# A change to a kernel

A Trainium2 kernel in raw Bass. Each change is traced through the code before it is run; then its result is given, and at the end why.

## The inputs

From the reference program:

~~~python
D_MODEL = 1024
BATCH = 1
SEQ = 128
DEPTH = 2
DEC_BATCH = 1
DEC_SEQ = 512
PAST_LEN = 128
GRID_W = 64
N_MIXERS = 2
N_DA = (DEPTH + 1) // 2
N_MLA = DEPTH // 2
DA_HEADS = 8
DA_HEAD_DIM = 64
DA_V_DIM = 2 * DA_HEAD_DIM
MLA_HEADS = 16
MLA_Q_LORA = 512
MLA_KV_LORA = 256
MLA_NOPE = 64
MLA_ROPE = 32
MLA_QK_DIM = MLA_NOPE + MLA_ROPE
MLA_V_DIM = 64
PEER_HEADS = 8
PEER_N_KEYS = 128
PEER_N_EXPERTS = PEER_N_KEYS * PEER_N_KEYS
PEER_KEY_DIM = 256
PEER_HALF = PEER_KEY_DIM // 2
PEER_TOPK = 16
Q_BLOCK = 128
TOK_BLOCK = 128
ROPE_BASE = 10000.0
EPS = 1e-6
kernel_name = "hybrid_diffattn_mla_peer_prefix_dit_step"
~~~

The reference program's inputs, by name, type and shape:

~~~text
x_prompt: float32 [1, 128, 1024]
x_sample: float32 [1, 512, 1024]
cache_da_k: float32 [1, 1, 128, 16, 64]
cache_da_v: float32 [1, 1, 128, 8, 128]
cache_mla_ckv: float32 [1, 1, 128, 256]
cache_mla_kpe: float32 [1, 1, 128, 32]
c: float32 [1, 1024]
c_ctx: float32 [1024]
norm1: float32 [2, 1024]
norm2: float32 [2, 1024]
ada_w: float32 [2, 1024, 6144]
ada_b: float32 [2, 6144]
da_wq: float32 [1, 1024, 1024]
da_wk: float32 [1, 1024, 1024]
da_wv: float32 [1, 1024, 1024]
da_wo: float32 [1, 1024, 1024]
da_q_norm: float32 [1, 64]
da_k_norm: float32 [1, 64]
da_lq1: float32 [1, 64]
da_lk1: float32 [1, 64]
da_lq2: float32 [1, 64]
da_lk2: float32 [1, 64]
da_subln: float32 [1, 128]
mla_wdq: float32 [1, 1024, 512]
mla_qa_norm: float32 [1, 512]
mla_wuq: float32 [1, 512, 1536]
mla_wdkv: float32 [1, 1024, 288]
mla_kv_norm: float32 [1, 256]
mla_wukv: float32 [1, 256, 2048]
mla_q_norm: float32 [1, 96]
mla_k_norm: float32 [1, 96]
mla_wo: float32 [1, 1024, 1024]
peer_wq: float32 [2, 1024, 2048]
peer_keys: float32 [2, 8, 2, 128, 128]
peer_u: float32 [2, 16384, 1024]
peer_v: float32 [2, 16384, 1024]
~~~

## The kernel

This version passes the check below. Parts that the changes do not touch are left out, as marked.

~~~python
from contextlib import ExitStack
import numpy as np
import concourse.bass as bass
from concourse import mybir
F32 = mybir.dt.float32
F32R = mybir.dt.float32r
U32 = mybir.dt.uint32
ALU = mybir.AluOpType
ACT = mybir.ActivationFunctionType
AX = mybir.AxisListType.X
P = 128
D = 1024
DC = D // P
TS, TP, TC = 512, 128, 128
T = TS + TP
TK = T + TC
SEG = ((0, 0, TS), (1, TS, T))
EPS = 1e-6
HDA, DDA, VDA = 8, 64, 128
HM, DN, DR, DV = 16, 64, 32, 64
DQ = DN + DR
GH = HM // 2
# ... lines 23 to 28 left out
TB = T // P
# ... lines 30 to 32 left out
GSLOTS = 6
NEG = -3.0e38
SLOTS = 3
N_FIRST, N_MID, N_LATE = 4, 16, 24
J_WQ, J_WK, J_WV, J_WO0 = 4, 6, 8, 10
# ... lines 38 to 40 left out
def mixed(nc, cst, inp, outs, g_dram, x_dram):
    es = ExitStack()
    sems = {}
    def sem(name):
        if name not in sems:
            sems[name] = es.enter_context(nc.semaphore(name))
        return sems[name]
    def sb(stack, name, shape, dt=F32):
        return stack.enter_context(nc.sbuf_tensor(name, shape, dt))
    xT = sb(es, "xT", [P, DC, T])
    hT = sb(es, "hT", [P, DC, T])
# ... lines 52 to 54 left out
    c_silu = sb(es, "c_silu", [P, DC, 2])
    norms = sb(es, "norms", [P, 4, DC])
    gains = sb(es, "gains", [P, 16])
    lam = sb(es, "lam", [P, 8])
    consts = sb(es, "consts", [P, 4, P])
# ... lines 60 to 65 stand in the diff
    ps = es.enter_context(nc.psum_tensor("ps", [P, 8, 512], F32))
    ones, ident, rot_da, rot_pe = (consts[:, k, :] for k in range(4))
    def bank2(b, n=T, p=P):
        return ps[0:p, b:b + 2, :].rearrange("p a n -> p (a n)")[:, 0:n]
    def product(e, out, lhsT, rhs, start, stop):
        n = rhs.shape[-1]
        e.matmul(out[:, 0:512], lhsT, rhs[:, 0:512], start=start, stop=stop)
        return e.matmul(out[:, 512:n], lhsT, rhs[:, 512:n], start=start, stop=stop)
    def chunk_in(e, j):
        e.wait_ge(sem(f"chunk_in{j % SLOTS}"), 16 * (j // SLOTS + 1))
    def load_chunk(sp, ring, j, read):
        if j - SLOTS in read:
            sp.wait_ge(*read[j - SLOTS])
        sp.dma_start(ring[:, j % SLOTS, :], inp["wts"][j]).then_inc(sem(f"chunk_in{j % SLOTS}"), 16)
    def mod_column(pe, out, w, nb):
        for dc in range(DC):
# ... lines 82 to 90 left out
    def modulation(ring, lam_in, indT):
        with nc.Block() as block:
# ... lines 93 to 101 left out
                sp.dma_start(indT[:], inp["indT"]).then_inc(sem("inputs_in"), 16)
# ... lines 103 to 105 left out
            def _(pe):
                pe.wait_ge(sem("silu"), 1)
                for j in range(N_FIRST):
                    chunk_in(pe, j)
                    w = ring[:, j % SLOTS, :].rearrange("p (c n) -> p c n", c=DC)
                    for nb in range(4):
                        mm = mod_column(pe, ps[:, 4, (4 * j + nb) * 2:(4 * j + nb) * 2 + 2], w, nb)
                    mm.then_inc(sem("ada_mm"), 1)
            @block.scalar
            def _(act):
                act.wait_ge(sem("c_in"), 16)
                act.activation(c_silu[:], c_in[:], ACT.Silu).then_inc(sem("silu"), 1)
                act.wait_ge(sem("mod_v"), 4)
                act.activation(lam[:, 0:2], lam[:, 0:2], ACT.Exp).then_inc(sem("silu"), 1)
            @block.vector
            def _(v):
                v.memset(eps[:], EPS)
                s = sem("mod_v")
# ... lines 124 to 136 left out
                add_bias(v, 0, 0, 4 * N_FIRST, ps[:, 4, 0:8 * N_FIRST]).then_inc(s, 1)
                v.wait_ge(s, 8)
                scale_norm(v, 0, 0).then_inc(s, 1)
    def norm(l, half, sq):
        n = f"norm{half}_"
        with nc.Block() as block:
            @block.scalar
            def _(act):
                for k in range(DC):
                    act.activation(sq[:, k, :], xT[:, k, :], ACT.Square).then_inc(sem(n + "sq"), 1)
                act.wait_ge(sem(n + "mm"), 1)
                act.activation(sq[:, 0, :], bank2(0), ACT.Sqrt, bias=eps[:], scale=1.0 / D).then_inc(sem(n + "sd"), 1)
                for k in range(DC):
                    for c, a, b in SEG:
                        act.wait_ge(sem(n + "v"), 1 + 2 * k + c + 1)
                        act.activation(hT[:, k, a:b], hT[:, k, a:b], ACT.Identity,
                                       bias=mod[:, l, 24 * half + k, c:c + 1])
            @block.tensor
            def _(pe):
                for k in range(DC):
                    pe.wait_ge(sem(n + "sq"), k + 1)
                    mm = product(pe, bank2(0), ones, sq[:, k, :], k == 0, k == DC - 1)
                mm.then_inc(sem(n + "mm"), 1)
            @block.vector
            def _(v):
                v.wait_ge(sem(n + "sd"), 1)
                v.reciprocal(sq[:, 1, :], sq[:, 0, :]).then_inc(sem(n + "v"), 1)
                v.wait_ge(sem(n + "v"), 1)
                for k in range(DC):
                    for c, a, b in SEG:
# ... lines 167 to 175 stand in the diff
                sp.dma_start(cos[:], inp["cos_da"]).then_inc(sem("da_in"), 16)
                sp.dma_start(sin[:], inp["sin_da"]).then_inc(sem("da_in"), 16)
                sp.dma_start(V[:, 5, :], inp["cache_v"]).then_inc(sem("da_in"), 16)
                sp.dma_start(kT[:, :, T:TK], inp["cache_k"]).then_inc(sem("da_in"), 16)
                read = {J_WQ + c: (sem("qk_mm"), 4 * (c + 1)) for c in range(4)}
                read |= {J_WV + c: (sem("v_mm"), 5 * (c + 1)) for c in range(2)}
                for j in range(J_WQ, J_WV + 2):
# ... lines 183 to 208 stand in the diff
                        chunk_in(pe, j)
                    if i >= 2:
                        pe.wait_ge(sem("qk_a"), 2 * (i - 1))
                    w = ring[:, j % SLOTS, :].rearrange("p (c n) -> p c n", c=DC)
                    for dc in range(DC):
                        mm = product(pe, bank2(2 * (i % 2)), w[:, dc, (i % 4) * P:(i % 4 + 1) * P], hT[:, dc, :],
                                     dc == 0, dc == DC - 1)
# ... lines 216 to 250 stand in the diff
                    which, nb = divmod(i, 8)
                    act.wait_ge(sem("qk_mm"), i + 1)
                    act.activation((qT, kT)[which][:, nb, 0:T], bank2(2 * (i % 2)), ACT.Identity,
                                   scale=gains[:, which:which + 1]).then_inc(sem("qk_a"), 1)
# ... lines 255 to 268 stand in the diff
                    if m >= 2:
                        pool.wait_ge(sem("ad_acc"), 2 * DC * (m - 1))
# ... lines 271 to 278 stand in the diff
                        v.wait_ge(sem("ad_sum"), m - 1)
                    for dc in range(DC):
                        for c in range(2):
                            a, by = acc[m % 2][:, c, :], c_silu[:, dc, c:c + 1]
                            if dc == 0:
                                v.tensor_scalar(a, w[:, dc, :], by, None, ALU.mult).then_inc(s, 1)
# ... lines 285 to 327 stand in the diff
                    hd, qb = items[w]
                    for c in range(2):
                        q = qT[64 * c:64 * c + 64, hd, qb * P:(qb + 1) * P]
                        k = kT[64 * c:64 * c + 64, hd, :]
                        if w:
                            pe.wait_ge(sem("da_exp"), 2 * (w - 1) + c + 1)
                        if qb < 4:
                            pe.matmul(ps[:, 2 * c, :], q, k[:, 0:TS], start=True, stop=True)
                            mm = pe.matmul(ps[:, 2 * c + 1, 0:TC], q, k[:, T:TK], start=True, stop=True)
                        else:
                            mm = pe.matmul(ps[:, 2 * c, 0:TP], q, k[:, TS:T], start=True, stop=True)
                        mm.then_inc(sem("da_s"), 1)
# ... lines 340 to 350 stand in the diff
                    blocks = (0, 1, 2, 3, 5) if qb < 4 else (4,)
                    pe.wait_ge(sem("da_pT"), w + 1)
                    if w >= 2:
                        pe.wait_ge(sem("da_o"), w - 1)
                    for k, kb in enumerate(blocks):
# ... lines 356 to 399 stand in the diff
                    act.wait_ge(sem("da_t"), w + 1)
                    if w >= 2:
                        act.wait_ge(sem("da_pv"), w - 1)
                    act.copy(pT[:, w % 2, 0:n], bank2(4, n)).then_inc(sem("da_pT"), 1)
                def results(w):
# ... lines 405 to 417 stand in the diff
            def _(act):
                for h in range(HDA):
                    if h >= 2:
                        act.wait_ge(sem("sub_mm"), h - 1)
                    act.activation(scr[:, 1 + h % 2, :], oT[:, h, :], ACT.Square).then_inc(sem("sub_sq"), 1)
                act.wait_ge(sem("sub_mm"), HDA)
                act.activation(scr[0:16, 0, :], bank2(0, T, 16), ACT.Sqrt, bias=eps[0:16], scale=1.0 / VDA)\
                   .then_inc(sem("sub_sd"), 1)
# ... lines 426 to 438 left out
            def _(v):
                v.wait_ge(sem("sub_sd"), 1)
                v.reciprocal(scr[0:16, 3, :], scr[0:16, 0, :]).then_inc(sem("sub_v"), 1)
                for h in range(HDA):
                    v.wait_ge(sem("sub_bc"), h + 1)
                    v.scalar_tensor_tensor(oT[:, h, :], oT[:, h, :], gains[:, 2:3], bank2(2 + 2 * (h % 3)),
                                           ALU.mult, ALU.mult).then_inc(sem("sub_v"), 1)
# ... lines 446 to 449 left out
            def _(sp):
                read = {j0 + c: (sem(n + "mm"), 4 * (c + 1)) for c in range(2)}
                for j in nxt:
                    load_chunk(sp, ring, j, read)
# ... lines 454 to 465 left out
                    mm.then_inc(sem(n + "mm"), 1)
            @block.vector
            def _(v):
                for nb in range(DC):
                    v.wait_ge(sem(n + "mm"), nb + 1)
                    for c, a, b in SEG:
                        v.scalar_tensor_tensor(xT[:, nb, a:b], bank2(2 * (nb % 4))[:, a:b], mod[:, l, 16 + nb, c:c + 1],
                                               xT[:, nb, a:b], ALU.mult, ALU.add).then_inc(sem(n + "v"), 1)
    def mla_compress(ring, cqT, ckvT, kpeT, kpe_sq, kpe_rot, cos, sin, scr):
        parts = [("q", nb) for nb in range(4)] + [("kv", nb) for nb in range(3)]
        with nc.Block() as block:
# ... lines 477 to 490 left out
                sp.wait_ge(sem("stored"), 64)
                sp.wait_ge(sem("mla_in"), 80)
            @block.tensor
            def _(pe):
                def squares(i):
                    which, nb = parts[i]
# ... lines 497 to 537 left out
            def _(v):
# ... lines 539 to 547 left out
                turned = scr[0:DR, 1:3, :].rearrange("p a n -> p (a n)")[:, 0:TK]
# ... lines 549 to 554 left out
    def mla_heads(g, ring, indT, cqT, ckvT, kpe_sq, kpe_rot, qT, kT, V, rsq, cos, sin, scr, xk, qp, turns):
# ... lines 556 to 560 left out
        items = [("rope", 0), ("rope", 1)] + [("q", b) for b in range(4)] + [("k", b) for b in range(4)]
        evicted = [2, 4, 7, 10, 13, 16, 19, 22, 25, 28]
        cols = lambda kind: TK if kind == "k" else T
        with nc.Block() as block:
            @block.sync
            def _(sp):
                if g == 0:
                    load_chunk(sp, ring, J_GROUP + 3, {J_GROUP: (sem(n + "mm"), 6)})
                else:
                    load_chunk(sp, ring, J_WO1, {})
                    load_chunk(sp, ring, J_WO1 + 1, {J_GROUP + 2: (sem(n + "mm"), 6)})
            @block.tensor
            def _(pe):
                def squares(i):
# ... lines 575 to 577 left out
                    which = ind[:, 2, b, :] if kind == "rope" else ind[:, 0, b, :]
                    product(pe, bank2(6 if kind == "k" else 4, m, 16), which, xk[:, i % 2, 0:m],
                            i == 0, i in (5, 9)).then_inc(sem(n + "sq"), 1)
                def rotate(b):
                    if b:
                        pe.wait_ge(sem(n + "turned"), 1)
                    else:
                        pe.wait_ge(sem(n + "sd"), 1)
                    product(pe, bank2(4), rot_pe, qp[:, b, :], True, True).then_inc(sem(n + "rot"), 1)
                chunk_in(pe, jq)
                chunk_in(pe, jk)
                for i, (kind, b) in enumerate(items):
                    m, at = cols(kind), 2 * (i % 2)
# ... lines 591 to 599 left out
                    mm.then_inc(sem(n + "mm"), 1)
# ... lines 601 to 615 left out
                pe.wait_ge(sem(n + "turned"), 2)
# ... lines 617 to 620 left out
                pe.wait_ge(sem(n + "rs"), 1)
# ... lines 622 to 627 left out
            def _(act):
                for i, (kind, b) in enumerate(items):
                    m, at = cols(kind), 2 * (i % 2)
                    act.wait_ge(sem(n + "mm"), i + 1)
                    if kind == "rope":
                        act.activation(qp[:, b, :], bank2(at), ACT.Identity, scale=gains[:, 12:13]).then_inc(sem(n + "a"), 1)
                    else:
                        t, col = (qT, 9) if kind == "q" else (kT, 10)
                        for c in range(2):
                            act.activation(t[0:DN, 2 * b + c, 0:m], bank2(at, m)[DN * c:DN * (c + 1)], ACT.Identity,
                                           scale=gains[DN * c:DN * (c + 1), col:col + 1]).then_inc(sem(n + "a"), 1)
# ... lines 639 to 653 left out
            def _(v):
                w = sem(n + "w")
                for b in range(2):
                    turned = turns[:, b, :]
                    v.wait_ge(sem(n + "rot"), b + 1)
                    v.tensor_tensor(turned, bank2(4), sin[:, 0:T], ALU.mult).then_inc(sem(n + "turned"), 1)
                    v.tensor_tensor(qp[:, b, :], qp[:, b, :], cos[:, 0:T], ALU.mult).then_inc(w, 1)
                    v.wait_ge(w, 5 * b + 1)
                    v.wait_ge(sem(n + "turned"), b + 1)
# ... lines 663 to 666 left out
                v.reciprocal(scr[0:16, 0, :], scr[0:16, 0, :]).then_inc(sem(n + "rs"), 1)
                v.wait_ge(sem(n + "sdT"), 1)
                v.reciprocal(rsq[:, 0], ps[:, 4, 0:16 * TB].rearrange("p (b h) -> p b h", h=16)).then_inc(w, 1)
                v.wait_ge(w, 11)
                v.tensor_scalar(rsq[:, 1], rsq[:, 0], -DQ ** -0.5, None, ALU.mult).then_inc(w, 1)
                v.tensor_scalar(rsq[:, 2], rsq[:, 0], DQ ** -0.5, None, ALU.mult).then_inc(w, 1)
# ... lines 673 to 677 left out
    def mla_attention(g, qT, kT, V, rsq, oT, pr, pT):
        items = [(h, qb) for h in range(GH) for qb in range(TB)]
        n_ = "ma_"
        o = g * len(items)
        def width(qb):
            return T if qb < 4 else TP
        with nc.Block() as block:
            @block.tensor
            def _(pe):
                def scores(w):
                    h, qb = items[w]
# ... lines 689 to 691 left out
                    if qb < 4:
                        pe.matmul(ps[:, b, :], q, k[:, 0:TS], start=True, stop=True)
                        mm = pe.matmul(ps[:, b + 1, 0:TC], q, k[:, T:TK], start=True, stop=True)
                    else:
                        mm = pe.matmul(ps[:, b, 0:TP], q, k[:, TS:T], start=True, stop=True)
                    mm.then_inc(sem(n_ + "s"), 1)
# ... lines 698 to 704 stand in the diff
                        mm = pe.transpose(bank2(4)[:, k * P:(k + 1) * P], pr[:, w % 2, 0, k * P:(k + 1) * P], ident)
                    mm.then_inc(sem(n_ + "t"), 1)
                def values(w):
                    h, qb = items[w]
                    blocks = (0, 1, 2, 3, 5) if qb < 4 else (4,)
                    pe.wait_ge(sem(n_ + "pT"), o + w + 1)
                    if w >= 2:
                        pe.wait_ge(sem(n_ + "o"), o + w - 1)
                    for k, kb in enumerate(blocks):
                        mm = pe.matmul(ps[:, 6 + w % 2, 0:P], V[:, kb, (h // 2) * P:(h // 2 + 1) * P],
                                       pT[:, w % 2, k * P:(k + 1) * P], start=k == 0, stop=k == len(blocks) - 1)
                    mm.then_inc(sem(n_ + "pv"), 1)
# ... lines 717 to 726 stand in the diff
                def maxima(w):
                    n = width(items[w][1])
# ... lines 729 to 735 stand in the diff
                    n = width(items[w][1])
# ... lines 737 to 749 stand in the diff
                def exps(w):
                    h, qb = items[w]
                    n = width(qb)
# ... lines 753 to 759 stand in the diff
                    h, qb = items[w]
                    n = width(qb)
                    act.wait_ge(sem(n_ + "t"), o + w + 1)
                    if w >= 2:
                        act.wait_ge(sem(n_ + "pv"), o + w - 1)
                    act.copy(pT[:, w % 2, 0:n], bank2(4, n)).then_inc(sem(n_ + "pT"), 1)
                def results(w):
                    h, qb = items[w]
                    act.wait_ge(sem(n_ + "pv"), o + w + 1)
                    r = 64 * (h % 2)
                    act.copy(oT[r:r + 64, (g * GH + h) // 2, qb * P:(qb + 1) * P], ps[r:r + 64, 6 + w % 2, 0:P])\
                       .then_inc(sem(n_ + "o"), 1)
# ... lines 772 to 778 left out
    def expert_choice(l, w3, pqT, keysT, selT, rows, gates, sc, s2, cand, c2, vals, idxu, posu, idxf, ranks, posf, fs,
                      steps, eq, sel, dec, decu, low):
        n_ = "ch_"
# ... lines 782 to 789 left out
        SUB, DIRECT = 16, 6
# ... lines 791 to 793 left out
        with nc.Block() as block:
# ... lines 795 to 815 left out
            def _(pe):
# ... lines 817 to 848 left out
                def late_half(h):
                    pe.wait_ge(sem(f"late_in{h % 2}"), 16 * (h // 2 + 1))
                    for nb in range(2):
                        at = 384 + (2 * h + nb) * 2
# ... lines 853 to 876 left out
                    pe.wait_ge(sem("mod_v"), 13)
# ... lines 878 to 882 left out
            def _(act):
# ... lines 884 to 902 left out
                def scaled(r):
                    act.wait_ge(sem("gm_eq"), r + 1)
                    for t in range(DIRECT, SUB):
                        at = act.activation(one2[:, r % 2, t, :], one2[:, r % 2, t, :], ACT.Identity,
# ... lines 907 to 1065 left out
                    add_bias(v, 1, 0, 48, ps[:, 4, 384:480]).then_inc(sem("mod_v"), 1)
                    v.wait_ge(sem("mod_v"), 13)
                    for half in range(2):
                        scale_norm(v, 1, half).then_inc(sem("mod_v"), 1)
                for r in range(STEPS):
                    gate_step(r)
    def experts(l, rows, gates, hs, ht, Us, Vs, Gt, rawu, rawv, Ws, gbuf, act4):
        n_ = "ex_"
        N = P // NE
        NI = 2 * P
# ... lines 1076 to 1085 left out
        with nc.Block() as block:
            @block.sync
            def _(sp):
# ... lines 1089 to 1102 left out
                sp.wait_ge(sem(n_ + "acc"), NI)
                sp.dma_start(xT[:], x_dram).then_inc(sem("x_back"), 16)
            @block.gpsimd
            def _(pool):
                for m in range(NI):
                    b, j = divmod(m, P)
                    if m >= GSLOTS:
                        pool.wait_ge(sem(n_ + "acc"), m - GSLOTS + 1)
# ... lines 1111 to 1117 stand in the diff
                    for k in range(NE):
                        pe.wait_ge(sem(n_ + "ul"), NE * i + k + 1)
                        if i >= 1:
                            pe.wait_ge(sem(n_ + "gelu"), NE * (i - 1) + k + 1)
                        for dc in range(DC):
# ... lines 1123 to 1163 left out
            def _(act):
# ... lines 1165 to 1216 left out
                for tb in range(3):
                    act.copy(Yd[tb], ps[:, 2 * tb:2 * tb + 2, :].rearrange("p a n -> p (a n)")).then_inc(sem(n_ + "yc"), 1)
            @block.vector
            def _(v):
# ... lines 1221 to 1232 left out
                    v.tensor_tensor(Wf[:, k, :], Wf[:, k, :], Gc[i % 2][:, k, :], ALU.mult)\
                     .then_inc(sem(n_ + "wg"), 1)
                def rest_w(i, k):
                    v.wait_ge(sem(n_ + "wh"), NE * i + k + 1)
                    v.tensor_tensor(Ws[i % 2][1][:, k, :], Wf[:, k, :], Ws[i % 2][0][:, k, :].bitcast(F32), ALU.subtract)\
# ... lines 1238 to 1244 stand in the diff
                        v.scalar_tensor_tensor(u, u, 1.0, ht[:, m // P, :], ALU.mult, ALU.mult,
                                               accum_out=act4[:, n % 2, m % 2:m % 2 + 1]).then_inc(sem(n_ + "dot"), 1)
                def accs(n):
                    v.wait_ge(sem(n_ + "rg"), n + 1)
                    c = 2 * n
# ... lines 1250 to 1252 left out
                    for m in (2 * n, 2 * n + 1):
                        y, x, w = Yg[m % 2], slots[m % GSLOTS][:, D:2 * D], act4[:, n % 2, 2 + m % 2:3 + m % 2]
                        if m % P < 2:
                            v.tensor_scalar(y, x, w, None, ALU.mult).then_inc(sem(n_ + "acc"), 1)
                        else:
                            v.wait_ge(sem(n_ + "acc"), m - 1)
                            v.scalar_tensor_tensor(y, x, w, y, ALU.mult, ALU.add).then_inc(sem(n_ + "acc"), 1)
                    if (2 * n + 2) % P == 0:
                        v.wait_ge(sem(n_ + "acc"), 2 * n + 2)
                        b = 2 * n // P
                        v.tensor_tensor(Yb[b], Yg[0], Yg[1], ALU.add).then_inc(sem(n_ + "ysum"), 1)
                        v.wait_ge(sem(n_ + "ysum"), b + 1)
                v.wait_ge(sem(n_ + "hh"), 1)
                v.tensor_tensor(hs[1][:], hT[:, :, 0:TD], hs[0][:].bitcast(F32), ALU.subtract).then_inc(sem(n_ + "hl"), 1)
# ... lines 1267 to 1281 left out
                for dc in range(DC):
                    v.wait_ge(sem(n_ + "yt"), dc + 1)
                    for c, a, b in SEG:
                        v.scalar_tensor_tensor(xT[:, dc, a:b], bank2(2 * (dc % 4))[:, a:b], mod[:, l, 40 + dc, c:c + 1],
                                               xT[:, dc, a:b], ALU.mult, ALU.add).then_inc(sem(n_ + "x"), 1)
# ... lines 1287 to 1308 left out
    with es:
        with ExitStack() as st:
            indT = sb(st, "indT_da", [16, 2, 8, P])
            with ExitStack() as s2:
                modulation(ring, sb(s2, "lam_in", [P, 4, DDA]), indT)
            kT = sb(st, "kT", [P, HDA, TK])
            norm(0, 0, kT[:, :, 0:T])
            qT = sb(st, "qT", [P, HDA, T])
# ... lines 1317 to 1325 stand in the diff
        with ExitStack() as st:
            indT = sb(st, "indT_mla", [16, 2, 8, P])
            with nc.Block() as block:
                @block.sync
                def _(sp):
                    for name in sorted(sems):
                        if name.startswith(("ch_", "gm_", "ex_", "norm", "wo_")):
                            sp.sem_clear(sems[name])
                    sp.dma_start(indT[:], inp["indT"]).then_inc(sem("mla_in"), 16)
                    for j in range(J_WDQ, J_WDQ + 2):
                        load_chunk(sp, ring, j, {})
            with ExitStack() as s2:
                norm(1, 0, sb(s2, "sq_mla", [P, DC, T]))
# ... lines 1339 to 1345 stand in the diff
            qT, kT = sb(st, "qTm", [P, GH, T]), sb(st, "kTm", [P, GH, TK])
            V = sb(st, "Vm", [P, 6, GH * DV])
            for g in range(2):
                with ExitStack() as s2:
                    mla_heads(g, ring, indT, cqT, ckvT, kpe_sq, kpe_rot, qT, kT, V, rsq, cos, sin,
# ... lines 1351 to 1355 left out
        with nc.Block() as block:
            @block.sync
            def _(sp):
                sp.dma_start(outs["y"], xT[:]).then_inc(sem("stored"), 16)
                sp.wait_ge(sem("stored"), 80)
LAM_INIT = 0.8 - 0.6 * float(np.exp(-0.3 * 0))
OUTS = {"y": (P, DC, T), "da_k": (P, HDA, TP), "da_v": (TP, HDA * VDA), "ckv": (P, 2, TP), "kpe": (DR, TP)}
def rope_tables():
# ... lines 1364 to 1367 left out
    for rows, width, first, d in ((64, T, 0, 64), (DR, TK, 0, DR)):
        cos, sin = np.ones((rows, width), f), np.zeros((rows, width), f)
# ... lines 1370 to 1392 left out
def kernel(**inputs):
# ... lines 1394 to 1421 left out
    ind = np.zeros((P, 3, 8, 16), f)
    indT = np.zeros((16, 2, 8, P), f)
# ... lines 1424 to 1470 left out
    outs = {k: nc.dram_tensor("out_" + k, s, F32, kind="ExternalOutput").ap() for k, s in OUTS.items()}
# ... lines 1472 to 1481 left out
~~~

## The check

Each version is built for the chip and then run in the instruction-level simulator with its race detector on. The run must end, and the outputs must be finite and agree with the reference within bounds. A version can fail by a data race, a semaphore race, a deadlock, NaN or inf, wrong values, a read of memory that it has not written, or a refusal by the build. The simulator fills memory that was never written with NaN and refuses most reads of bytes that still belong to an earlier tile.

## Change 1, to the kernel above

~~~diff
--- before.py
+++ after.py
@@ -60,6 +60,7 @@
     ind = sb(es, "ind", [P, 3, 8, 16])
     iota = sb(es, "iota", [P, P])
     steps = sb(es, "steps", [P, 3, 16])
+    rsq = sb(es, "rsq", [P, 3, TB, 16])
     eps = sb(es, "eps", [P, 1])
     small = sb(es, "small", [P, 64])
     ring = sb(es, "ring", [P, SLOTS, 4096])
@@ -167,9 +168,10 @@
                         v.scalar_tensor_tensor(hT[:, k, a:b], xT[:, k, a:b],
                                                mod[:, l, 24 * half + 8 + k, c:c + 1], sq[:, 1, a:b],
                                                ALU.mult, ALU.mult).then_inc(sem(n + "v"), 1)
-    def diff_qkv(ring, indT, qT, kT, V, cos, sin, scr, abuf):
-        rs = scr[:, 0, :]
+    def diff_qkv(ring, indT, qT, kT, V, rsq, cos, sin, scr, abuf):
         acc = [scr[:, k, 0:512].rearrange("p (c n) -> p c n", c=2) for k in (0, 3)]
+        sd_q, sd_k, turned = scr[0:16, 4, :], scr[0:16, 0, :], scr[:, 5, :]
+        V_BANKS = (0, 2, 6, 7)
         with nc.Block() as block:
             @block.sync
             def _(sp):
@@ -183,26 +185,55 @@
                     load_chunk(sp, ring, j, read)
                 for c in range(2):
                     load_chunk(sp, ring, J_WO0 + c, read)
-                sp.wait_ge(sem("rot_v"), 4 * 16)
-                sp.dma_start(outs["da_k"], kT[:, :, TS:T]).then_inc(sem("stored"), 16)
                 sp.wait_ge(sem("v_copied"), 10)
                 sp.dma_start(outs["da_v"], V[:, 4, :]).then_inc(sem("stored"), 16)
-                sp.wait_ge(sem("stored"), 32)
+                sp.wait_ge(sem("k_v"), 8)
+                sp.dma_start(outs["da_k"], kT[:, :, TS:T]).then_inc(sem("stored"), 16)
             @block.tensor
             def _(pe):
-                def column_sums(m, bank):
+                def column_sums(m):
                     pe.wait_ge(sem("ad_acc"), 2 * DC * (m + 1))
                     for nb in range(2):
                         for c in range(2):
-                            at = 256 + 8 * (m // 4) + 4 * (m % 2) + 2 * nb + c
-                            mm = pe.matmul(ps[:, bank, at:at + 1], acc[m % 2][:, c, nb * P:(nb + 1) * P], ones[:, 0:1],
-                                           start=True, stop=True)
+                            at = 256 + 4 * (m // 2) + 2 * nb + c
+                            mm = pe.matmul(ps[:, 1 + 2 * (m % 2), at:at + 1], acc[m % 2][:, c, nb * P:(nb + 1) * P],
+                                           ones[:, 0:1], start=True, stop=True)
                     mm.then_inc(sem("ad_sum"), 1)
                 def squares(i):
-                    which, nb = divmod(i, 8)
                     pe.wait_ge(sem("qk_a"), 2 * (i + 1))
-                    product(pe, bank2(4 + 2 * which, T, 16), ind[:, 0, nb, :], scr[:, 1 + i % 2, :],
-                            nb == 0, nb == 7).then_inc(sem("sq_mm"), 1)
+                    if i == 8:
+                        pe.wait_ge(sem("sd_a"), 1)
+                    product(pe, bank2(4, T, 16), ind[:, 0, i % 8, :], scr[:, 1 + i % 2, :],
+                            i % 8 == 0, i % 8 == 7).then_inc(sem("sq_mm"), 1)
+                def rotate(i):
+                    if i:
+                        pe.wait_ge(sem("rot_v"), 3 * (i - 1) + 1)
+                    product(pe, bank2(6), rot_da, (qT, kT)[i // 8][:, i % 8, 0:T], True, True).then_inc(sem("rot_mm"), 1)
+                def values(i):
+                    c, tb = divmod(i, 5)
+                    if tb == 0:
+                        chunk_in(pe, J_WV + c)
+                    if i == 2:
+                        pe.wait_ge(sem("rot_v"), 3 * 15 + 1)
+                    if i >= 4:
+                        pe.wait_ge(sem("v_copied"), i - 3)
+                    w = ring[:, (J_WV + c) % SLOTS, :].rearrange("p (c n) -> p c n", c=DC)
+                    for dc in range(DC):
+                        mm = pe.matmul(ps[:, V_BANKS[i % 4], :], hT[:, dc, tb * P:(tb + 1) * P], w[:, dc, :],
+                                       start=dc == 0, stop=dc == DC - 1)
+                    mm.then_inc(sem("v_mm"), 1)
+                def turn_sd():
+                    pe.wait_ge(sem("sd_a"), 2)
+                    for tb in range(TB):
+                        mm = pe.transpose(ps[:, 5, 256 + tb * 16:256 + (tb + 1) * 16], sd_q[:, tb * P:(tb + 1) * P],
+                                          ident[0:16, 0:16])
+                    mm.then_inc(sem("sd_t"), 1)
+                def spread_k(nb):
+                    if nb == 0:
+                        pe.wait_ge(sem("rs_v"), 2)
+                    else:
+                        pe.wait_ge(sem("k_v"), nb)
+                    product(pe, bank2(4), indT[:, 0, nb, :], sd_k, True, True).then_inc(sem("k_mm"), 1)
                 for i in range(16):
                     j = J_WQ + i // 4
                     if i % 4 == 0:
@@ -216,35 +247,19 @@
                     mm.then_inc(sem("qk_mm"), 1)
                     if i >= 1:
                         squares(i - 1)
-                    if 1 <= i <= N_MID // 2:
-                        for m in (2 * i - 2, 2 * i - 1):
-                            column_sums(m, 1 + 2 * ((i + 1) % 2))
+                        column_sums(i - 1)
+                    if i >= 2:
+                        rotate(i - 2)
                 squares(15)
-                pe.wait_ge(sem("mod_v"), 11)
-                for i in range(10):
-                    c, tb = divmod(i, 5)
-                    if tb == 0:
-                        chunk_in(pe, J_WV + c)
-                    if i < 4:
-                        pe.wait_ge(sem("qk_a"), 32)
-                    else:
-                        pe.wait_ge(sem("v_copied"), i - 3)
-                    w = ring[:, (J_WV + c) % SLOTS, :].rearrange("p (c n) -> p c n", c=DC)
-                    for dc in range(DC):
-                        mm = pe.matmul(ps[:, i % 4, :], hT[:, dc, tb * P:(tb + 1) * P], w[:, dc, :],
-                                       start=dc == 0, stop=dc == DC - 1)
-                    mm.then_inc(sem("v_mm"), 1)
-                pe.wait_ge(sem("v_copied"), 10)
-                pe.wait_ge(sem("rs_v"), 2)
-                for i in range(16):
-                    which, nb = divmod(i, 8)
-                    b = 4 * (i % 2)
-                    if i >= 2:
-                        pe.wait_ge(sem("rot_v"), 4 * (i - 1))
-                    t = (qT, kT)[which]
-                    product(pe, bank2(b), rot_da, t[:, nb, 0:T], True, True)
-                    product(pe, bank2(b + 2), indT[:, 0, nb, :], rs[32 * which:32 * which + 16, :] if which == 0 else scr[0:16, 3, :],
-                            True, True).then_inc(sem("rot_mm"), 1)
+                column_sums(15)
+                rotate(14)
+                values(0)
+                rotate(15)
+                values(1)
+                turn_sd()
+                for i in range(2, 10):
+                    values(i)
+                    spread_k(i - 2)
             @block.scalar
             def _(act):
                 for i in range(16):
@@ -255,14 +270,17 @@
                     if i >= 2:
                         act.wait_ge(sem("sq_mm"), i - 1)
                     act.activation(scr[:, 1 + i % 2, :], bank2(2 * (i % 2)), ACT.Square).then_inc(sem("qk_a"), 1)
-                for which in range(2):
-                    act.wait_ge(sem("sq_mm"), 8 * (which + 1))
-                    act.activation(scr[0:16, 4 + which, :], bank2(4 + 2 * which, T, 16), ACT.Sqrt,
-                                   bias=eps[0:16], scale=1.0 / DDA).then_inc(sem("sd_a"), 1)
+                    if i == 8:
+                        act.wait_ge(sem("sq_mm"), 8)
+                        act.activation(sd_q, bank2(4, T, 16), ACT.Sqrt, bias=eps[0:16], scale=1.0 / DDA)\
+                           .then_inc(sem("sd_a"), 1)
+                act.wait_ge(sem("sq_mm"), 16)
+                act.wait_ge(sem("ad_sum"), N_MID)
+                act.activation(sd_k, bank2(4, T, 16), ACT.Sqrt, bias=eps[0:16], scale=1.0 / DDA).then_inc(sem("sd_a"), 1)
                 for i in range(10):
                     c, tb = divmod(i, 5)
                     act.wait_ge(sem("v_mm"), i + 1)
-                    act.copy(V[:, tb, c * 512:(c + 1) * 512], ps[:, i % 4, :]).then_inc(sem("v_copied"), 1)
+                    act.copy(V[:, tb, c * 512:(c + 1) * 512], ps[:, V_BANKS[i % 4], :]).then_inc(sem("v_copied"), 1)
             @block.gpsimd
             def _(pool):
                 for m in range(N_MID):
@@ -271,8 +289,8 @@
                     pool.dma_start(abuf[:, m % 2, :], inp["ada_mid"][m]).then_inc(sem(f"ada_in{m % 2}"), 16)
             @block.vector
             def _(v):
-                s = sem("ad_acc")
-                for m in range(N_MID):
+                def weigh(m):
+                    s = sem("ad_acc")
                     w = abuf[:, m % 2, :].rearrange("p (c n) -> p c n", c=DC)
                     v.wait_ge(sem(f"ada_in{m % 2}"), 16 * (m // 2 + 1))
                     if m >= 2:
@@ -285,43 +303,52 @@
                             else:
                                 v.wait_ge(s, 2 * DC * m + 2 * (dc - 1) + c + 1)
                                 v.scalar_tensor_tensor(a, w[:, dc, :], by, a, ALU.mult, ALU.add).then_inc(s, 1)
+                def rotated(i):
+                    r, t = sem("rot_v"), (qT, kT)[i // 8][:, i % 8, 0:T]
+                    if i:
+                        v.wait_ge(r, 3 * i)
+                    v.wait_ge(sem("rot_mm"), i + 1)
+                    v.tensor_tensor(turned, bank2(6), sin[:, 0:T], ALU.mult).then_inc(r, 1)
+                    v.tensor_tensor(t, t, cos[:, 0:T], ALU.mult).then_inc(r, 1)
+                    v.wait_ge(r, 3 * i + 2)
+                    v.tensor_tensor(t, t, turned, ALU.add).then_inc(r, 1)
+                for m in range(N_MID):
+                    weigh(m)
+                    if m == 1:
+                        v.wait_ge(sem("da_in"), 64)
+                    if m >= 2:
+                        rotated(m - 2)
+                rotated(14)
+                rotated(15)
+                v.wait_ge(sem("sd_a"), 2)
+                v.reciprocal(sd_k, sd_k).then_inc(sem("rs_v"), 1)
+                v.wait_ge(sem("sd_t"), 1)
+                v.reciprocal(rsq[:, 0], ps[:, 5, 256:256 + 16 * TB].rearrange("p (b h) -> p b h", h=16)).then_inc(sem("rs_v"), 1)
+                v.wait_ge(sem("rs_v"), 2)
+                v.tensor_scalar(rsq[:, 1], rsq[:, 0], -DDA ** -0.5, None, ALU.mult).then_inc(sem("rs_v"), 1)
+                v.tensor_scalar(rsq[:, 2], rsq[:, 0], DDA ** -0.5, None, ALU.mult).then_inc(sem("rs_v"), 1)
+                v.wait_ge(sem("rot_v"), 3 * 16)
                 v.wait_ge(sem("ad_sum"), N_MID)
-                v.wait_ge(sem("qk_mm"), 16)
-                v.wait_ge(sem("qk_a"), 32)
-                odd = lambda a: a.rearrange("p (a b k) c -> p b a k c", b=2, k=4)
+                odd = lambda a: a.rearrange("p (a b k) c -> p b a k c", b=2, k=2)
                 for b in range(2):
                     v.tensor_tensor(odd(mod[:, 0, 4 * N_FIRST:48, :])[:, b],
-                                    ps[:, 1 + 2 * b, 256:256 + 2 * N_MID].rearrange("p (a k c) -> p a k c", k=4, c=2),
+                                    ps[:, 1 + 2 * b, 256:256 + 2 * N_MID].rearrange("p (a k c) -> p a k c", k=2, c=2),
                                     odd(ada_b[:, 0, 4 * N_FIRST:48].unsqueeze(2).to_broadcast([P, 32, 2]))[:, b],
                                     ALU.add).then_inc(sem("mod_v"), 1)
                 v.wait_ge(sem("mod_v"), 11)
                 scale_norm(v, 0, 1).then_inc(sem("mod_v"), 1)
-                for which in range(2):
-                    v.wait_ge(sem("sd_a"), which + 1)
-                    v.reciprocal(scr[0:16, 3 * which, :], scr[0:16, 4 + which, :]).then_inc(sem("rs_v"), 1)
-                v.wait_ge(sem("da_in"), 64)
-                n = 0
-                for i in range(16):
-                    which, nb = divmod(i, 8)
-                    b = 4 * (i % 2)
-                    t = (qT, kT)[which][:, nb, 0:T]
-                    turned = scr[:, 1 + i % 2, :]
-                    v.wait_ge(sem("rot_mm"), i + 1)
-                    v.tensor_tensor(turned, bank2(b), sin[:, 0:T], ALU.mult).then_inc(sem("rot_v"), 1)
-                    v.tensor_tensor(t, t, cos[:, 0:T], ALU.mult).then_inc(sem("rot_v"), 1)
-                    n += 2
-                    v.wait_ge(sem("rot_v"), n)
-                    v.tensor_tensor(t, t, turned, ALU.add).then_inc(sem("rot_v"), 1)
-                    n += 1
-                    v.wait_ge(sem("rot_v"), n)
-                    v.tensor_tensor(t, t, bank2(b + 2), ALU.mult).then_inc(sem("rot_v"), 1)
-                    n += 1
-    def diff_attention(qT, kT, V, oT, pr, pT):
+                for nb in range(8):
+                    t = kT[:, nb, 0:T]
+                    v.wait_ge(sem("k_mm"), nb + 1)
+                    v.tensor_tensor(t, t, bank2(4), ALU.mult).then_inc(sem("k_v"), 1)
+    def diff_attention(qT, kT, V, rsq, oT, pr, pT):
         items = [(hd, qb) for hd in range(HDA) for qb in range(TB)]
-        scale = DDA ** -0.5
         def width(qb):
             return T if qb < 4 else TP
         with nc.Block() as block:
+            @block.sync
+            def _(sp):
+                sp.wait_ge(sem("stored"), 32)
             @block.tensor
             def _(pe):
                 def scores(w):
@@ -340,11 +367,11 @@
                 def turns(w):
                     hd, qb = items[w]
                     blocks = (0, 1, 2, 3, 5) if qb < 4 else (4,)
-                    pe.wait_ge(sem("da_w"), 8 * (w + 1))
+                    pe.wait_ge(sem("da_w"), 8 * (w + 1) + (4 if w + 1 < len(items) else 0))
                     if w >= 1:
                         pe.wait_ge(sem("da_pT"), w)
                     for k in range(len(blocks)):
-                        mm = pe.transpose(bank2(4)[:, k * P:(k + 1) * P], pr[:, w % 2, 0, k * P:(k + 1) * P], ident)
+                        mm = pe.transpose(bank2(4)[:, k * P:(k + 1) * P], pr[:, w % 3, 0, k * P:(k + 1) * P], ident)
                     mm.then_inc(sem("da_t"), 1)
                 def values(w):
                     hd, qb = items[w]
@@ -356,44 +383,59 @@
                         mm = pe.matmul(ps[:, 6 + w % 2, 0:P], V[:, kb, hd * P:(hd + 1) * P], pT[:, w % 2, k * P:(k + 1) * P],
                                        start=k == 0, stop=k == len(blocks) - 1)
                     mm.then_inc(sem("da_pv"), 1)
-                for w in range(len(items) + 2):
+                for w in range(len(items) + 3):
                     if w < len(items):
                         scores(w)
-                    if 1 <= w <= len(items):
-                        turns(w - 1)
-                    if w >= 2:
-                        values(w - 2)
+                    if w >= 3:
+                        values(w - 3)
+                    if 2 <= w < len(items) + 2:
+                        turns(w - 2)
             @block.vector
             def _(v):
                 s = sem("da_w")
-                for w, (hd, qb) in enumerate(items):
-                    n, k0 = width(qb), 8 * w
-                    z = small[:, 16 * (w % 2):16 * (w % 2) + 16]
+                M = len(items)
+                def z_(w):
+                    return small[:, 16 * (w % 2):16 * (w % 2) + 16]
+                def at(w, k):
+                    if k <= 4:
+                        return k if w == 0 else 8 * w - 4 + k
+                    return 8 * w + k + (4 if w + 1 < M else 0)
+                def maxima(w):
+                    hd, qb = items[w]
+                    n, z = width(qb), z_(w)
                     for c in range(2):
                         v.wait_ge(sem("da_s"), 2 * w + c + 1)
                         v.tensor_reduce(z[:, c:c + 1], bank2(2 * c, n), AX, ALU.max).then_inc(s, 1)
-                        v.wait_ge(s, k0 + 2 * c + 1)
-                        v.tensor_scalar(z[:, 2 + c:3 + c], z[:, c:c + 1], -scale, None, ALU.mult).then_inc(s, 1)
+                        v.wait_ge(s, at(w, 2 * c + 1))
+                        v.tensor_scalar(z[:, 2 + c:3 + c], z[:, c:c + 1], rsq[:, 1, qb, 2 * hd + c:2 * hd + c + 1],
+                                        None, ALU.mult).then_inc(s, 1)
+                def weights(w):
+                    n, z = width(items[w][1]), z_(w)
                     v.wait_ge(sem("da_exp"), 2 * w + 2)
                     v.reciprocal(z[:, 6:8], z[:, 4:6]).then_inc(s, 1)
-                    v.wait_ge(s, k0 + 5)
+                    v.wait_ge(s, at(w, 5))
                     v.tensor_tensor(z[:, 8:9], z[:, 7:8], lam[:, 4:5], ALU.mult).then_inc(s, 1)
-                    p0, p1 = pr[:, w % 2, 0, 0:n], pr[:, w % 2, 1, 0:n]
+                    p0, p1 = pr[:, w % 3, 0, 0:n], pr[:, w % 3, 1, 0:n]
                     v.tensor_scalar(p0, p0, z[:, 6:7], None, ALU.mult).then_inc(s, 1)
-                    v.wait_ge(s, k0 + 7)
+                    v.wait_ge(s, at(w, 7))
                     v.scalar_tensor_tensor(p0, p1, z[:, 8:9], p0, ALU.mult, ALU.add).then_inc(s, 1)
+                maxima(0)
+                for w in range(M):
+                    if w + 1 < M:
+                        maxima(w + 1)
+                    weights(w)
             @block.scalar
             def _(act):
                 def exps(w):
                     hd, qb = items[w]
                     n = width(qb)
                     z = small[:, 16 * (w % 2):16 * (w % 2) + 16]
-                    if w >= 2:
-                        act.wait_ge(sem("da_t"), w - 1)
+                    if w >= 3:
+                        act.wait_ge(sem("da_t"), w - 2)
                     for c in range(2):
-                        act.wait_ge(sem("da_w"), 8 * w + 2 * c + 2)
-                        act.activation(pr[:, w % 2, c, 0:n], bank2(2 * c, n), ACT.Exp, bias=z[:, 2 + c:3 + c],
-                                       scale=scale, accum_out=z[:, 4 + c:5 + c]).then_inc(sem("da_exp"), 1)
+                        act.wait_ge(sem("da_w"), 2 * c + 2 if w == 0 else 8 * w - 2 + 2 * c)
+                        act.activation(pr[:, w % 3, c, 0:n], bank2(2 * c, n), ACT.Exp, bias=z[:, 2 + c:3 + c],
+                                       scale=rsq[:, 2, qb, 2 * hd + c:2 * hd + c + 1], accum_out=z[:, 4 + c:5 + c]).then_inc(sem("da_exp"), 1)
                 def copies(w):
                     hd, qb = items[w]
                     n = width(qb)
@@ -405,13 +447,13 @@
                     hd, qb = items[w]
                     act.wait_ge(sem("da_pv"), w + 1)
                     act.copy(oT[:, hd, qb * P:(qb + 1) * P], ps[:, 6 + w % 2, 0:P]).then_inc(sem("da_o"), 1)
-                for w in range(len(items) + 2):
+                for w in range(len(items) + 3):
                     if w < len(items):
                         exps(w)
-                    if 1 <= w <= len(items):
-                        copies(w - 1)
-                    if w >= 2:
-                        results(w - 2)
+                    if 2 <= w < len(items) + 2:
+                        copies(w - 2)
+                    if w >= 3:
+                        results(w - 3)
     def diff_subnorm(indT, oT, scr):
         with nc.Block() as block:
             @block.scalar
@@ -698,7 +740,7 @@
                 def turns(w):
                     h, qb = items[w]
                     blocks = (0, 1, 2, 3, 5) if qb < 4 else (4,)
-                    pe.wait_ge(sem(n_ + "w"), 4 * (o + w) + (6 if w + 1 < len(items) else 4))
+                    pe.wait_ge(sem(n_ + "w"), 4 * (o + w + 1))
                     if w >= 1:
                         pe.wait_ge(sem(n_ + "pT"), o + w)
                     for k in range(len(blocks)):
@@ -717,10 +759,10 @@
                 for w in range(len(items) + 2):
                     if w < len(items):
                         scores(w)
+                    if w >= 2:
+                        values(w - 2)
                     if 1 <= w <= len(items):
                         turns(w - 1)
-                    if w >= 2:
-                        values(w - 2)
             @block.vector
             def _(v):
                 s = sem(n_ + "w")
@@ -729,7 +771,7 @@
                     z = small[:, 16 * (w % 2):16 * (w % 2) + 16]
                     v.wait_ge(sem(n_ + "s"), o + w + 1)
                     v.tensor_reduce(z[:, 0:1], bank2(2 * (w % 2), n), AX, ALU.max).then_inc(s, 1)
-                    v.wait_ge(s, 4 * (o + w) + (1 if w == 0 else -1))
+                    v.wait_ge(s, 4 * (o + w) + 1)
                     h, qb = items[w]
                     v.tensor_scalar(z[:, 2:3], z[:, 0:1], rsq[:, 1, qb, h:h + 1], None, ALU.mult).then_inc(s, 1)
                 def weights(w):
@@ -737,13 +779,11 @@
                     z = small[:, 16 * (w % 2):16 * (w % 2) + 16]
                     v.wait_ge(sem(n_ + "exp"), o + w + 1)
                     v.reciprocal(z[:, 6:7], z[:, 4:5]).then_inc(s, 1)
-                    v.wait_ge(s, 4 * (o + w) + (5 if w + 1 < len(items) else 3))
+                    v.wait_ge(s, 4 * (o + w) + 3)
                     p0 = pr[:, w % 2, 0, 0:n]
                     v.tensor_scalar(p0, p0, z[:, 6:7], None, ALU.mult).then_inc(s, 1)
-                maxima(0)
                 for w in range(len(items)):
-                    if w + 1 < len(items):
-                        maxima(w + 1)
+                    maxima(w)
                     weights(w)
             @block.scalar
             def _(act):
@@ -753,7 +793,7 @@
                     z = small[:, 16 * (w % 2):16 * (w % 2) + 16]
                     if w >= 2:
                         act.wait_ge(sem(n_ + "t"), o + w - 1)
-                    act.wait_ge(sem(n_ + "w"), 4 * (o + w) + (2 if w == 0 else 0))
+                    act.wait_ge(sem(n_ + "w"), 4 * (o + w) + 2)
                     act.activation(pr[:, w % 2, 0, 0:n], bank2(2 * (w % 2), n), ACT.Exp, bias=z[:, 2:3],
                                    scale=rsq[:, 2, qb, h:h + 1], accum_out=z[:, 4:5]).then_inc(sem(n_ + "exp"), 1)
                 def copies(w):
@@ -1111,7 +1151,7 @@
                     c = b * P + j
                     pool.indirect_dma_start(out=slots[m % GSLOTS], out_offset=None, in_=inp[f"uv{l}"],
                                             in_offset=bass.IndirectOffsetOnAxis(ap=rows[:, c:c + 1], axis=0))\
-                        .then_inc(sem(f"row_in{l}{m % GSLOTS}"), 16)
+                        .then_inc(sem(f"ex_row_in{m % GSLOTS}"), 16)
             @block.tensor
             def _(pe):
                 def up(i):
@@ -1238,7 +1278,7 @@
                      .then_inc(sem(n_ + "wl"), 1)
                 def dots(n):
                     for m in (2 * n, 2 * n + 1):
-                        v.wait_ge(sem(f"row_in{l}{m % GSLOTS}"), 16 * (m // GSLOTS + 1))
+                        v.wait_ge(sem(f"ex_row_in{m % GSLOTS}"), 16 * (m // GSLOTS + 1))
                         if m >= 4:
                             v.wait_ge(sem(n_ + "rw"), n - 1)
                         u = slots[m % GSLOTS][:, 0:D]
@@ -1317,9 +1357,9 @@
             V = sb(st, "V", [P, 6, HDA * VDA])
             with ExitStack() as s2:
                 cos, sin = sb(s2, "cos_da", [P, T]), sb(s2, "sin_da", [P, T])
-                diff_qkv(ring, indT, qT, kT, V, cos, sin, sb(s2, "scr_da", [P, 6, T]), sb(s2, "abuf", [P, 2, 2048]))
+                diff_qkv(ring, indT, qT, kT, V, rsq, cos, sin, sb(s2, "scr_da", [P, 6, T]), sb(s2, "abuf", [P, 2, 2048]))
             with ExitStack() as s2:
-                diff_attention(qT, kT, V, hT, sb(s2, "pr_da", [P, 2, 2, T]), sb(s2, "pT_da", [P, 2, T]))
+                diff_attention(qT, kT, V, rsq, hT, sb(s2, "pr_da", [P, 3, 2, T]), sb(s2, "pT_da", [P, 2, T]))
             diff_subnorm(indT, hT, kT[:, 0:4, 0:T])
             out_product(0, ring, hT, J_WO0, range(J_PQ[0], J_PQ[0] + 3))
         expert_layer(0)
@@ -1339,7 +1379,6 @@
             cqT = sb(st, "cqT", [P, 4, T])
             ckvT = sb(st, "ckvT", [P, 2, TK])
             kpeT, kpe_sq, kpe_rot = (sb(st, name, [DR, TK]) for name in ("kpeT", "kpe_sq", "kpe_rot"))
-            rsq = sb(st, "rsq", [P, 3, TB, 16])
             cos, sin = sb(st, "cos_mla", [P, TK]), sb(st, "sin_mla", [P, TK])
             with ExitStack() as s2:
                 mla_compress(ring, cqT, ckvT, kpeT, kpe_sq, kpe_rot, cos, sin, sb(s2, "scr_c", [P, 4, T]))
~~~

### Trace

1. Hunks in order.
 - `rsq` `[P,3,TB,16]` moves to the outer stack (960 B per partition).
 - `diff_qkv` gets `rsq`, `sd_q` (scr 4), `sd_k` (scr 0), `turned` (scr 5) and `V_BANKS`; `da_k` is stored after `k_v` 8, and its final wait leaves the block.
 - PE: `column_sums` re-indexed, q and k squares share banks 4–5, `rotate` uses 6–7, `values` uses 0, 2, 6, 7, `turn_sd` uses bank 5, `spread_k` uses 4–5.
 - ACT: `sd_q` at i = 8, `sd_k` after the loop.
 - DVE: `weigh`, `rotated`, rsq production, new `mod` rearrange, k scaling.
 - `diff_attention`: `stored` wait, three `pr` slots, turns lag 2, values lag 3, maxima one ahead, `rsq` scales.
 - `mla_attention`: maxima back in step; values before turns.
 - `row_in{l}` becomes `ex_row_in`.
 - Calls and allocations follow.

2. `column_sums(m)`: bank 1+2*(m%2), columns 256+4*(m//2)+2nb+c. For m = 0: bank 1, 256..259; m = 7: bank 3, 268..271; m = 15: bank 3, 284..287. Does `start=True` hit an open group? At trip i, product i is complete and i+1 has not begun; the call uses product i-1's bank, whose ACT reads ended because `squares(i-1)` waited for `qk_a` 2i. The next product clears that bank's bits but writes only columns 0:128 of it. By the Trainium skill's PSUM page the clear leaves data alone, so the sums survive.

3. Does the `mod` gather match? Column 16+2m+nb, with "(a b k)", b=2, k=2, gives m = 2a+b and k = nb. The PSUM side "(a k c)" is 256+4a+2k+c, eight a's, 32 columns. Both views are [P,8,2,2]. `modulation` leaves `mod_v` at 9; the two adds make 11, and the wait for 11 precedes `scale_norm`, making 12. Consistent with the later 13.

4. Squares for q and k share banks 4–5. `squares(8)` waits `sd_a` 1, incremented by the ACT sqrt after `sq_mm` 8. Is there a cycle? `squares(7)` is on PE at trip 8 and needs `qk_a` 16 (ACT item 7); ACT item 8 finishes its two activations from product 8, then waits for `sq_mm` 8. PE issues `squares(7)` right after product 8. No cycle.

5. `sd_k` lies over `acc[0]` = `scr[:,0,0:512]`. ACT waits `sq_mm` 16 and `ad_sum` 16, so every column-sum read of acc is over; `weigh(15)` precedes that through `ad_acc`. `sd_q`, `turned`, `acc[1]` and the square slots are rows 4, 5, 3, 1 and 2. Distinct.

6. `rotate(i)` and `rotated(i)`. First: PE trip 2 issues `rotate(0)` after `squares(1)` waited `qk_a` 4, so q block 0 is written. DVE at m = 2 waits `rot_mm` 1; increments are 1, 2, wait 2, then 3. `rotate(1)` waits `rot_v` 1, the end of the bank 6–7 read. Middle: `rotate(7)` needs 19, met by op one of `rotated(6)`. Last: `rotate(15)` needs 43, `rotated(15)` ends at 48. The in-place `t*cos` follows `rot_mm`, so PE has finished reading t. `turned` is rewritten after `rot_v` 3i. Tables cos and sin are covered by `da_in` 64 at m = 1.

7. Could PE and DVE lock? DVE order is weigh(m), rotated(m-2). weigh(m) needs `ad_sum` m-1, from `column_sums(m-2)` at PE trip m-1. PE trip m needs weigh(m-1), then `rotate(m-2)` needs op one of `rotated(m-3)`, which DVE does at step m-1. At trip 15: `column_sums(14)` needs weigh(14); `rotate(13)` needs 37, from `rotated(12)` at m = 14. Then `column_sums(15)` needs weigh(15), which waits `ad_sum` 14. DVE goes on to rotated(13), and `rotate(14)` follows. Closed.

8. Tail banks. `values(0)` and `values(1)` take banks 0 and 2, released by `qk_a` 32 in `squares(15)`. `values(2)` takes bank 6 after `rot_v` 46, op one of rotated(15), whose read covered 6 and 7. From i = 4, `v_copied` i-3 frees bank `V_BANKS[i%4]`. Banks 1 and 3 stay untouched while DVE reads `mod` sums. `turn_sd` writes bank 5 columns 256..335 after `sd_a` 2. Does `spread_k(0)` disturb these before the rsq read? It waits `rs_v` 2, the second increment being the reciprocal that reads bank 5. Each later spread waits `k_v` nb. The transpose takes [16,128] with a 16×16 identity to [128,16]: legal shape and fp32.

9. Is the tail free of a lock? DVE waits `sd_t`, which PE issues after `values(1)`; PE waits `rs_v` 2, then `k_v`. ACT copies follow its sqrt, which needs only `ad_sum` 16 and squares. SP waits `qk_mm`, `v_mm` 5, `v_copied` 10, then `k_v` 8; none depends on a later SP action, since chunks 8 and 9 were loaded before it needs `v_mm` 5 for chunk 11.

10. Stores: `da_k` may still be reading kT when attention starts. PE only reads kT there, and SP waits `stored` 32 before `diff_subnorm` takes kT as scratch. DVE's rot_v 48 wait precedes the k scaling, so `da_k` carries final values.

11. Numerics: q is now unnormalized, but scores have query tokens on partitions, and `rsq[:,.,qb,2*hd+c]` is the reciprocal rms at token qb*128+p. Bias is -max*r*scale and scale r*scale, with r positive, so the softmax is the same. `ind[:,0,nb,:]` assigning heads 2nb+c lies in left-out lines; the former `indT` spreading used the same table pair.

12. Attention counts. DVE: maxima(0) 1–4, maxima(1) 5–8, weights(0) 9–12, maxima(2) 13–16, weights(1) 17–20. `at(1,1)`=5, `at(0,5)`=9, `at(2,1)`=13, `at(1,8)`=20. Last, M = 40: maxima(39) 309–312, weights(38) 313–316, weights(39) 317–320; `at(39,5)`=317. `exps(1)` waits 6 and 8; `turns(0)` waits 12; `turns(39)` waits 320. All match.

13. Reuse. `exps(w)` writes pr slot w%3 after `da_t` w-2, so turns(w-3) is done, and that had waited weights(w-3), the reader of pr half 1. z slots: `exps(w+1)` writes z 4:6 after maxima(w+1), which DVE issues after weights(w-1); the waited count includes all of it. Banks: `scores(w+1)` for c waits that exp of w, which followed its max read; bank pairs 0–1 and 2–3 stay separate.

14. Lock test at trip w: `exps(w)` needs scores(w); PE reaches it past turns(w-3), needing weights(w-3). Maxima(w+1) precedes weights(w), and needs PE past turns(w-2), needing weights(w-2), earlier on DVE. `values(w-3)` needs copies(w-3), done at ACT trip w-1 after turns(w-3). `copies(w-2)` waits turns(w-2) of PE trip w. Final trips 40–42 drain turns 38, 39 and values 37–39. No cycle.

15. MLA: increments 1..4 per item, waits 4(o+w)+1, +2, +3, +4; group 1 starts at o = 40, count 160. At PE trip w, values(w-2) needs copies(w-2), which ACT does after turns(w-2) of trip w-1. The score guard and ACT's trip loop are left out, but neither changed.

16. `ex_row_in`: layer 0 waits every DMA in `dots`, and the clear block matches "ex_", so layer 1 restarts at 0. Without that prefix the waits would pass early; here they do not. Six names replace twelve, against three new ones (`sd_t`, `k_mm`, `k_v`).

17. Space: attention scratch is 20480 B against the 36864 B of the qkv scope that it follows, so `pr_da` sets no peak. The 960 B of `rsq` now also stands during the expert stages, whose total cannot be formed.

18. No fault was found. The riskiest new access is `spread_k(0)` writing bank 5, which holds the transposed deviations; `pe.wait_ge(sem("rs_v"), 2)` closes it. What remains open is the unseen SBUF peak and the hidden head map. The forecast is a pass.

Verdict before the run: it passes the check (chance of passing: 87 in 100).

### Result

The version deadlocked.

~~~text
DeadlockException: Deadlock detected!
simulate(): machine quiescent with 6 timeline(s) still parked — deadlock:
  Core 0: PL is stuck at I-26660 (DMACopy, kernel.py:1152): it waits for descriptor-ring space: Sem189 is 288 and must be >= 960.
  Core 0: ACT is stuck at I-34007 (Activation, kernel.py:1229): ex_dot (Sem203) is 113 and must be >= 114. DVE I-36253 (TensorScalarPtr, kernel.py:1285) would add 1, but comes 1 instruction after I-36252, where DVE is stuck; 142 more instructions would add to it.
  Core 0: SP is stuck at I-26042 (DMACopy, kernel.py:1142): ex_vl (Sem180) is 56 and must be >= 58. DVE I-36288 (TensorTensor, kernel.py:1267) would add 1, but comes 21 instructions after I-36252, where DVE is stuck; 71 more instructions would add to it.
  Core 0: DVE is stuck at I-36252 (EventSemaphore, just before kernel.py:1285): ex_row_in5 (Sem189) is 288 and must be >= 304. PL I-26660 (DMACopy, kernel.py:1152) would add 16, but PL is stuck at it; 23 more instructions would add to it.
  Core 0: PE is stuck at I-29876 (EventSemaphore, just before kernel.py:1164): ex_ul (Sem178) is 58 and must be >= 59. DVE I-36258 (TensorTensor, kernel.py:1263) would add 1, but comes 4 instructions after I-36252, where DVE is stuck; 69 more instructions would add to it.
~~~

## Trying a fix

Pool's DMACopy waits for descriptor-ring space: Sem189, named `ex_row_in5` on DVE's line, is 288 and must reach 960. With 256 gathers over six slots, slot 5 takes 42 per layer, or 672; 960 is 672 + 288. The ring therefore counts both layers, whereas `sp.sem_clear` zeroed the semaphore between them because the new name begins with `ex_`. Pool cannot issue m = 113, so `dots` lacks 304 = 16 * 19. ACT's `ex_dot` 114, SP and PE follow; the sixth timeline is not printed. The rename set this off: `row_in{l}` was outside the clear. This repair leaves these gather semaphores uncleared. Six shared names can stay if layer 1's waits start from each slot's layer 0 total, 43 or 42 gathers. Other printed Pool semaphores, `ada_in`, escape the prefixes.

~~~diff
--- before.py
+++ after.py
@@ -1152,5 +1152,5 @@
                     pool.indirect_dma_start(out=slots[m % GSLOTS], out_offset=None, in_=inp[f"uv{l}"],
                                             in_offset=bass.IndirectOffsetOnAxis(ap=rows[:, c:c + 1], axis=0))\
-                        .then_inc(sem(f"ex_row_in{m % GSLOTS}"), 16)
+                        .then_inc(sem(f"row_slot{m % GSLOTS}"), 16)
             @block.tensor
             def _(pe):
@@ -1279,5 +1279,6 @@
                 def dots(n):
                     for m in (2 * n, 2 * n + 1):
-                        v.wait_ge(sem(f"ex_row_in{m % GSLOTS}"), 16 * (m // GSLOTS + 1))
+                        before = l * ((NI - m % GSLOTS + GSLOTS - 1) // GSLOTS)
+                        v.wait_ge(sem(f"row_slot{m % GSLOTS}"), 16 * (before + m // GSLOTS + 1))
                         if m >= 4:
                             v.wait_ge(sem(n_ + "rw"), n - 1)
~~~

The name `row_slot` matches no cleared prefix, so slot 5 stands at 672 when layer 1 begins and reaches 960 at its eighteenth gather there. The offset is 43 for slots 0 to 3 and 42 for slots 4 and 5, so m = 113 waits for 976. The largest count is 1376, and six names remain six. The risks are a left-out use of the old name and a fault after this point, such as the MLA order's results; both look small. Chance of passing: 91 in 100.

The patched version passed the check.

The run confirms that an uncleared `row_slot` count with layer-adjusted waits passes; the patched version was not run on a chip. It cures the deadlock that the check reported, adds no order and keeps six semaphores shared by both layers, giving up only their reset between layers. Neither hunk was run alone, but the arithmetic needs both: without the offset, layer 1's waits would pass on layer 0's count. The risks named in the forecast did not show.

## Why change 1 failed

The rule that decides the case is that ring space is judged by a count of the gathers that runs on over both layers, compared with the gathers' own semaphore; `sem_clear` zeroes the semaphore but not that count. It comes from the message and its arithmetic; the code shows only the clear. Why the wait first bites at m = 113 is not shown, since the ring's size is not printed. Before the change, a separate, uncleared name for each layer protected these lines. Whether a chip would hang is unsettled: nothing printed shows if the ring wait is in the program or in the simulator's model.

The trace in hindsight. Step 16 reached the place and closed it wrongly: "the clear block matches "ex_", so layer 1 restarts at 0. Without that prefix the waits would pass early; here they do not." That holds for the waits in `dots`. It assumed that these were the only users of the count, and treated the clear as harmless.

The gathers are issued by `pool.indirect_dma_start`, and the Trainium skill's DMA page says that the Pool path writes descriptors into rings in an SBUF carveout; its hang page names that limit. No step asked how ring space is won back over 512 gathers. The rename's entry into the cleared set was the visible warning.

Step 18's "No fault was found" falls with it. The other hunks stand unaltered in the patched version, which passed.

To carry over. When a change, by a rename or otherwise, lets a `sem_clear` reset the completion semaphore of Pool DMAs while more of them are still to be issued on it, check the ring-space accounting on that semaphore as well as the kernel's own waits.
